# Two-layer transformer trunk with several sparse attention branches and gated feed-forward

A Trainium2 kernel in Tile, and a series of changes to it. Each change is traced through the code, then its result is given.

For each of two layers the kernel projects the normalised input through seven column chunks of `w_in`, runs compressed, windowed, indexed and dilated attention branches, applies `w_out`, and then a feed-forward block whose sums are added to the residual `xr` in SBUF. Each `mm3` product is done as three float32r products of high and low halves: `weight` loads a tile into tag `"st"`, Scalar rounds the high half into tag `"hl"`, and the low half is the remainder. Projections are Python generators in the list `dense`; `fill(n)` advances them n steps, and closures in `later` run a set number of steps after their projection has ended. Tile gives out the slots of each tag and emits the semaphores between Tensor, Vector, Scalar, GpSimd and the DMA queues.

## The inputs

The reference program's inputs, by name, type and shape:

~~~text
x: float32 [1, 256, 1024]
norm1_g: float32 [2, 1024]
w_in: float32 [2, 1024, 2615]
cmp_pos: float32 [2, 2, 32, 64]
cmp_w1: float32 [2, 2, 2048, 128]
cmp_w2: float32 [2, 2, 128, 64]
w_out: float32 [2, 1024, 1024]
norm2_g: float32 [2, 1024]
w_up: float32 [2, 1024, 5632]
conv_w: float32 [2, 3, 2816]
conv_b: float32 [2, 2816]
w_down: float32 [2, 2816, 1024]
final_g: float32 [1024]
~~~

## The kernel

This version passes the check below. Parts that the changes do not touch are left out, as marked.

~~~python
import math
from contextlib import ExitStack, nullcontext
from functools import partial
from itertools import chain, zip_longest
import numpy as np
import concourse.bass as bass
import concourse.tile as tile
from concourse import mybir
from concourse._compat import with_exitstack
F32 = mybir.dt.float32
FR = mybir.dt.float32r
BF = mybir.dt.bfloat16
AF = mybir.ActivationFunctionType
OP = mybir.AluOpType
AX = mybir.AxisListType
L = 256
D = 1024
DEPTH = 2
DFF = 2816
NEG = -1e30
GONE = -3e38
LAG = 3
AHEAD = 5
NST, NHL = 5, 8
EPS = 1e-6
C_TAB, C_CB, C_M01, C_BLK, C_SEL, C_CAUS = 0, 96, 128, 160, 168, 184
CONSTS_W = C_CAUS + 128
B_CAUS, B_DIL = 0, 256
P_N2, P_CB, P_POS, P_CW = 0, 16, 60, 124
PARAMS_W = P_CW + 132
PIECES = ((0, 384), (384, 336), (1103, 360), (719, 384), (1463, 384), (1847, 384), (2231, 384))
W_IN = {c: sum(n for _, n in PIECES[:j]) for j, (c, n) in enumerate(PIECES)}
GROUPS = ((0, 1), (2, 3), (4,), (5, 6), (7,))
CONSTB_W = B_DIL + 6 * 128
def shape_constants():
    def rope(rot):
        inv = 1.0 / (500000.0 ** (np.arange(0, rot, 2, dtype=np.float32) / np.float32(rot)))
        ang = np.arange(L, dtype=np.float32)[:, None] * inv[None, :].astype(np.float32)
        c, s = np.cos(ang).astype(np.float32), np.sin(ang).astype(np.float32)
        return np.concatenate([c, c], 1), np.concatenate([s, -s], 1)
# ... lines 41 to 61 left out
    import ml_dtypes
    return np.eye(128, dtype=np.float32), f, b.astype(ml_dtypes.bfloat16)
@with_exitstack
def trunk(ctx, tc, x, xt, w_in, cmp_w1, cmp_w2, w_out, w_up, w_down, final_g, gains, params, eye, consts_f, consts_b, out):
    nc = tc.nc
    V, S, G, PE = nc.vector, nc.scalar, nc.gpsimd, nc.tensor
    keep = ctx.enter_context(tc.tile_pool(name="keep", bufs=1))
    wst = ctx.enter_context(tc.tile_pool(name="wst", bufs=1))
    act = ctx.enter_context(tc.tile_pool(name="act", bufs=1))
    def banks(es, *layout):
        pools = {r: es.enter_context(tc.tile_pool(name="ps_" + r, bufs=n, space=bass.MemoryType.PSUM,
                                                  reuse_waits="tile")) for r, n in layout}
        return lambda r: pools[r].tile([128, 512], F32, name="b" + r, tag=r)
    turn = [0]
    def evac(o, i):
        turn[0] += 1
        if turn[0] % 2:
            S.copy(o, i)
        else:
            V.tensor_copy(o, i)
    xr = keep.tile([128, 2, D], F32, name="xr")
    ident = keep.tile([128, 128], F32, name="ident")
    cola = keep.tile([128, 16], F32, name="cola")
    nc.scalar.dma_start(cola, gains)
    zero = keep.tile([128, 256], BF, name="zero")
    V.memset(zero, 0.0)
    warm = keep.tile([128, 2], F32, name="warm")
    V.memset(warm, 0.0)
    S.activation(warm, warm, AF.Exp)
    cf = keep.tile([128, CONSTS_W], F32, name="cf")
    cb = keep.tile([128, CONSTB_W], BF, name="cb")
# ... lines 93 to 100 left out
    neghalf = keep.tile([128, 2], F32, name="neghalf")
    V.memset(neghalf, -0.5)
    cols = keep.tile([128, PARAMS_W], F32, name="cols")
    gain1 = [cola[:, 8 * i:8 * i + 8] for i in range(DEPTH)]
    gain2 = [cols[:, P_N2 + 8 * i:P_N2 + 8 * i + 8] for i in range(DEPTH)]
    colp = cols[:, P_POS:P_POS + 64].rearrange("p (l c j) -> p l c j", l=DEPTH, c=2)
    def after(ins):
        return tc.issue_after(ins) if ins else nullcontext()
    def weight(src, a, n, then=None, behind=(None, None), summed=False):
        st = wst.tile([128, 1024], F32, name="st", tag="st", bufs=NST)
        hl = wst.tile([128, 2048], FR, name="hl", tag="hl", bufs=NHL)
        sv = st[:, :a * n].rearrange("p (a n) -> p a n", a=a)
        hv, lv = (hl[:, z:z + a * n].rearrange("p (a n) -> p a n", a=a) for z in (0, 1024))
        nc.sync.dma_start(st[:, :a * n], src)
        if then:
            then()
        with after(behind[0]):
            S.copy(hv, sv)
        if summed:
            S.activation(lv, sv, AF.Copy, scale=-1.0)
            nc.gpsimd.dma_start(hl[:, 1024:1024 + a * n].bitcast(F32), st[:, :a * n], accum_op=OP.add)
            return hv, lv
        with after(behind[1]):
            V.tensor_sub(lv, sv, hv.bitcast(F32))
        return hv, lv
    def piece(w, o, p, n):
        return w[o:o + p * n].rearrange("(p n) -> p n", n=n)
    def w_in_chunk(i, c0, n, then=(None,) * 4, behind=(None, None)):
        w = piece(w_in[i], W_IN[c0] * D, 4 * 128, 2 * n)
        return [weight(w[h * 128:(h + 1) * 128], 2, n, then[h], behind, c0 > 1103 or c0 == 719) for h in range(4)]
    def rms(ss, name):
        ms = keep.tile([128, 2], F32, name=name + "m", tag="ms", bufs=2)
        r = keep.tile([128, 2], F32, name=name, tag="rstd", bufs=2)
        G.tensor_add(ms, ss[:, :, 0], ss[:, :, 1])
        G.tensor_scalar(ms, ms, 1.0 / D, EPS, op0=OP.mult, op1=OP.add)
        G.tensor_tensor(r, ms, neghalf, op=OP.pow)
        return r
    def sumsq(ss, t, n):
        junk = keep.tile([128, 512], BF, name="junk", tag="junk", bufs=1)
        return S.activation(junk, xr[:, t, n * 512:(n + 1) * 512], AF.Square, accum_out=ss[:, t, n:n + 1])
    def new_ssq():
        return keep.tile([128, 2, 2], F32, name="ssq", tag="ssq", bufs=2)
    def transposed(bank, src, gain, hi, lo, k0, nk, role="t"):
        b = bank(role)
        for j in range(nk):
            for t in range(2):
                PE.transpose(b[:, j * 256 + t * 128:j * 256 + (t + 1) * 128],
                             src[:, t, (k0 + j) * 128:(k0 + j + 1) * 128], ident)
        h, l = (z[k0 // 4][:, k0 % 4:k0 % 4 + nk, :] for z in (hi, lo))
        for j in range(nk):
            g = gain[:, k0 + j:k0 + j + 1]
            bj = b[:, j * 256:(j + 1) * 256]
            l0 = S.activation(h[:, j, :], bj, AF.Copy, scale=g)
            l1 = V.scalar_tensor_tensor(l[:, j, :], bj, g, h[:, j, :].bitcast(F32), op0=OP.mult, op1=OP.subtract)
        return l0, l1
    def act_half():
        z = act.tile([128, 4, 2, L], FR, name="ahl", tag="ahl", bufs=3)
        return z[:, :, 0, :], z[:, :, 1, :], z
    def act_pair():
        return tuple(zip(act_half(), act_half()))
    def mm3(b, ahi, alo, whi, wlo, first, last):
        PE.matmul(b, ahi, whi, start=first, stop=False)
        PE.matmul(b, ahi, wlo, start=False, stop=False)
        return PE.matmul(b, alo, whi, start=False, stop=last)
    for i in range(DEPTH):
        with ExitStack() as es:
            if i == 0:
                bank = banks(es, ("t", 2), ("d", 2), ("s", 2), ("o", 2))
            else:
                bank = banks(es, ("d", 2), ("s", 2), ("t", 2), ("o", 2))
            pj = es.enter_context(tc.tile_pool(name="pj", bufs=1, reuse_waits="tile"))
            tmp = es.enter_context(tc.tile_pool(name="tmp", bufs=2, reuse_waits="tile"))
            w2 = pj.tile([128, 2, 64], F32, name="w2")
            first = second = None
            if i == 0:
                def idle(n):
                    b = bank("d")
                    for j in range(n):
                        PE.matmul(b[:, :256], zero[:, 0:128], zero, start=j == 0, stop=j == n - 1)
                idle(20)
                xq = [tmp.tile([128, 2, L], F32, name="xq", tag="P", bufs=5) for _ in range(4)]
                nc.sync.dma_start(xq[0].rearrange("p k t -> p (k t)"), xt[0])
                ssq = new_ssq()
                hhi, hlo, hhl = act_pair()
                first, second = [], []
                def later_loads(j):
                    if j < 3:
                        nc.sync.dma_start(xq[j + 1].rearrange("p k t -> p (k t)"), xt[j + 1])
                    elif j == 3:
                        nc.sync.dma_start(ident, eye)
                    elif j == 5:
                        for t in range(2):
                            nc.sync.dma_start(xr[:, t, :], x[0, t * 128:(t + 1) * 128, :])
                    elif j == 7:
                        nc.sync.dma_start(cf, consts_f)
                for j in range(8):
                    if j < 4:
                        for b in range(2):
                            k = 2 * j + b
                            g, h = gain1[0][:, k:k + 1], hhi[k // 4][:, k % 4, :]
                            S.activation(h, xq[j][:, b], AF.Copy, scale=g)
                            V.scalar_tensor_tensor(hlo[k // 4][:, k % 4, :], xq[j][:, b], g, h.bitcast(F32),
                                                   op0=OP.mult, op1=OP.subtract)
# ... lines 204 to 207 left out
            rs8, rs16, rsh = (pj.tile([128, 2], F32, name=f"rs{j}") for j in range(3))
            def squares():
                for t in range(2):
                    sumsq(ssq, t, 0)
                    junk = pj.tile([128, 512], BF, name="junkv", tag="selb")
                    xs = xr[:, t, 512:D]
                    V.scalar_tensor_tensor(junk, xs, 1.0, xs, op0=OP.mult, op1=OP.mult, accum_out=ssq[:, t, 1:2])
            def scales():
                nonlocal rstd
                rstd = rms(ssq, "rstd")
                for r, f in ((rs8, -0.125), (rs16, 0.0625), (rsh, 0.5)):
                    last = G.tensor_scalar(r, rstd, f, None, op0=OP.mult)
                with after(last.ins):
                    if i == 0:
                        nc.gpsimd.dma_start(cols, params)
                    nc.gpsimd.dma_start(w2, cmp_w2[i].rearrange("h (c d) -> h c d", c=2))
                    if i == 0:
                        nc.gpsimd.dma_start(cb, consts_b)
            def project(c0, n, done, wh=None, role="d", lag=LAG):
                wh = wh or w_in_chunk(i, c0, n)
                bs = [bank(role), bank(role)]
                for half in range(4):
                    for t in range(2):
                        for k in range(2):
                            kk = half * 2 + k
                            q = slice(t * 128, (t + 1) * 128)
                            newest[0] = mm3(bs[t][:, :n], hhi[kk // 4][:, kk % 4, q], hlo[kk // 4][:, kk % 4, q],
                                wh[half][0][:, k, :], wh[half][1][:, k, :], kk == 0, kk == 7)
                        yield
                for t in range(2):
                    f = done(t, bs[t])
                    if f:
                        later.append([lag + t, f])
                yield
            dense, later, newest = [], [], [None]
            def fill(n=1000):
                while n and (dense or later):
                    n -= 1
                    for e in later:
                        e[0] -= 1
                    while later and later[0][0] <= 0:
                        later.pop(0)[1]()
                    while dense:
                        try:
                            next(dense[0])
                            break
                        except StopIteration:
                            dense.pop(0)
            def a_put(o, b, r, t):
                S.activation(o, b, AF.Copy, scale=r[:, t:t + 1])
            def v_put(o, b, r, t):
                V.tensor_scalar(o, b, r[:, t:t + 1], None, op0=OP.mult)
            def rope(src, dst, hw, t, e=None, twice=False):
                e = e or G
                o = 0 if hw == 8 else 32
                n = list(src.shape[:-1]) + [2 * hw]
                x1 = [slice(None)] * (len(n) - 1)
                cs, sn = tab[:, t, o:o + 2 * hw], tab[:, t, o + 2 * hw:o + 4 * hw]
                for _ in range(len(n) - 2):
                    cs, sn = cs[:, None], sn[:, None]
                p = tmp.tile(n, F32, name="rp", tag="rp")
                q = tmp.tile(n, F32, name="rq", tag="rq")
                at = lambda z, a, b: z[tuple(x1 + [slice(a, b)])]
                e.tensor_mul(p, at(src, 0, 2 * hw), cs.to_broadcast(n))
                e.tensor_mul(q, at(src, 0, 2 * hw), sn.to_broadcast(n))
                for a, b in ((0, hw), (hw, 0)):
                    u, v = at(p, a, a + hw), at(q, b, b + hw)
                    d = dst[..., a:a + hw]
                    if twice:
                        u, v = (z[:, :, None, :].to_broadcast(list(d.shape)) for z in (u, v))
                    e.tensor_add(d, u, v)
            def heads(ap, nh, d=64):
                return ap.rearrange("p (h d) -> p h d", h=nh, d=d)
            def turned(ins):
                b = bank("t")
                for j, src in enumerate(ins):
                    PE.transpose(b[:, j * 128:(j + 1) * 128], src, ident)
                return heads(b, 4, 128)[:, :len(ins), :]
            def scores(groups, qk):
                bs = [bank("s") for _ in groups]
                for j in range(max(map(len, groups))):
                    for b, segs in zip(bs, groups):
                        for t, h, o, nk in segs[j:j + 1]:
                            qa, ka = qk(t, h, nk)
                            PE.matmul(b[:, o:o + nk], qa, ka, start=True, stop=True)
                return bs
            def softmax_group(b, P, segs, mask, nm, den, col):
                for t, h, o, nk in segs:
                    c = slice(col(t, h), col(t, h) + 1)
                    V.tensor_tensor_reduce(P[:, o:o + nk], b[:, o:o + nk], mask(t, h), 1.0, 3e38, op0=OP.add,
                                           op1=OP.min, accum_out=nm[:, c])
                    S.activation(P[:, o:o + nk], P[:, o:o + nk], AF.Exp, bias=nm[:, c], scale=-1.0,
                                 accum_out=den[:, c])
            def split(o, src):
                S.copy(o[0], src)
                V.tensor_sub(o[1], src, o[0].bitcast(F32))
            def turn_P(P, n, tag="T"):
                b = bank("t")
                for j in range(n):
                    PE.transpose(b[:, j * 128:(j + 1) * 128], P[:, j * 128:(j + 1) * 128], ident)
                T = tmp.tile([128, 4, 128], F32, name="T", tag=tag, bufs={"T": 4, "P": 5}[tag])
                evac(T[:, :n, :], heads(b, 4, 128)[:, :n, :])
                return T
            def in_a_row(todo):
                last = None
                for product in chain(*zip_longest(*todo)):
                    if product:
                        with after(last):
                            last = product().ins
# ... lines 317 to 322 left out
                def product(t, hs, mv, j, nb):
                    c, p = hs[0] // 2, 64 - 64 * (hs[0] % 2)
                    return PE.matmul(acc[c // 2][p:p + 64, c % 2:c % 2 + len(hs), t, :], vv[:, 2, j, :], mv,
                                     start=t == 1 and j == 0, stop=t == 0)
# ... lines 327 to 332 left out
            def slot(t, h):
                return (h // 2, h % 2) if h < 4 or t else (2, 1)
            def pairs(src, t):
                o = 256 if t else 192
                return [src[:, 0:128], src[:, 128:256], src[:, o:o + 128]]
            def runs_of(segs):
                r = []
                for t, h, o, nk in segs:
                    if r and r[-1][0] == t and r[-1][1][0] // 4 == h // 4:
                        r[-1][1].append(h)
                    else:
                        r.append((t, [h], o, nk // 128))
                return r
            m0 = act_half()[:2]
            vv = pj.tile([128, 3, 2, 64], F32, name="vv")
            PI = pj.tile([128, 2, 360], F32, name="PI")
            def put_i(t, b):
                a_put(PI[:, t, 64:352], b[:, 64:352], rstd, t)
                a_put(vv[:, 2, t, :], b[:, 0:64], rstd, t)
                v_put(PI[:, t, 352:360], b[:, 352:360], rs16, t)
                rope(heads(PI[:, t, 64:352], 9, 32), heads(PI[:, t, 64:352], 9, 32), 4, t)
            ik = pj.tile([128, L], FR, name="ik")
            selb = pj.tile([128, 2, 256], BF, name="selb", tag="selb")
            def indexer_keys():
                kd = tmp.tile([128, 2, 4, 32], F32, name="kd", tag="Q", bufs=3)
                S.copy(kd, PI[:, :, None, 320:352].to_broadcast([128, 2, 4, 32]))
                b = bank("t")
                for t in range(2):
                    PE.transpose(b[:, t * 128:(t + 1) * 128], kd[:, t].rearrange("p a d -> p (a d)"), ident)
                S.copy(ik, b[:, :256])
                for p in (32, 96):
                    V.tensor_sub(ik[p:p + 32, :], b[p:p + 32, :256], ik[p:p + 32, :].bitcast(F32))
                yield
            def indexer(t):
                nk = 128 * (t + 1)
                per = 512 // nk
                acc = pj.tile([128, nk], F32, name=f"acc{t}")
                if t:
                    G.memset(acc[:, :128], 0.0)
                G.tensor_copy(acc[:, nk - 128:], causf)
                for g in range(2):
                    qd = tmp.tile([128, 4, 4, 32], F32, name="qd", tag="Q", bufs=3)
                    q4 = heads(PI[:, t, 64 + 128 * g:192 + 128 * g], 4, 32)
                    S.copy(qd, q4[:, :, None, :].to_broadcast([128, 4, 4, 32]))
                    b = bank("t")
                    for j in range(4):
                        PE.transpose(b[:, j * 128:(j + 1) * 128], qd[:, j].rearrange("p a d -> p (a d)"), ident)
                    iq = tmp.tile([128, 512], FR, name="iq", tag="iq", bufs=1)
                    S.copy(iq, b)
                    V.tensor_sub(iq[64:128, :], b[64:128, :], iq[64:128, :].bitcast(F32))
                    for h0 in range(0, 4, per):
                        b = bank("s")
                        for j in range(per):
                            PE.matmul(b[:, j * nk:(j + 1) * nk], iq[:, (h0 + j) * 128:(h0 + j + 1) * 128], ik[:, :nk],
                                      start=True, stop=True)
                        r = tmp.tile([128, 512], F32, name="rel", tag="Q", bufs=3)
                        S.activation(r, b, AF.Relu)
                        for j in range(per):
                            h = 352 + 4 * g + h0 + j
                            V.scalar_tensor_tensor(acc, r[:, j * nk:(j + 1) * nk], PI[:, t, h:h + 1], acc,
                                                   op0=OP.mult, op1=OP.add)
                        yield
                for k in range(8):
                    m8 = tmp.tile([128, 8], F32, name="m8", tag="m8")
                    V.max(m8, acc)
                    V.match_replace(acc, m8, acc, GONE)
                    if k % 2:
                        yield
                V.tensor_scalar(selb[:, t, :nk], acc, GONE, -NEG, op0=OP.not_equal, op1=OP.mult)
                V.tensor_tensor(selb[:, t, nk - 128:nk], selb[:, t, nk - 128:nk], causw[:, 128:256], op=OP.max)
            qbT = pj.tile([128, 2, 4, 128], F32, name="qbT")
            kbT = qbT[:, :, 3, :]
            def put_b(t, b):
                PB = tmp.tile([128, 448], F32, name="PB", tag="PX")
                a_put(PB[:, 0:320], b[:, 0:320], rs8, t)
                v_put(heads(PB[:, 320:448], 2), b[:, None, 320:384].to_broadcast([128, 2, 64]), rstd, t)
                rope(heads(PB, 7), heads(PB, 7), 8, t)
                return lambda: evac(qbT[:, t], turned(pairs(PB, t) + [PB[:, 320:448]]))
            PA = pj.tile([128, 2, 512], F32, name="PA", tag="PA")
            qcT = pj.tile([128, 2, 3, 128], F32, name="qcT", tag="qcT")
            qrT = pj.tile([128, 2, 5, 128], FR, name="qrT", tag="qrT")
            def put_a0(t, b):
                QR = tmp.tile([128, 5, 2, 64], F32, name="QR", tag="PX")
                a_put(QR, heads(b[:, 0:320], 5)[:, :, None, :].to_broadcast([128, 5, 2, 64]), rs8, t)
                v_put(PA[:, t, 0:320], b[:, 0:320], rs8, t)
                v_put(PA[:, t, 320:512].rearrange("p (a d) -> p a d", d=64)[:, 0:3:2, :],
                      b[:, None, 320:384].to_broadcast([128, 2, 64]), rstd, t)
                rope(QR[:, :, 0], QR, 8, t, V if i else G, twice=True)
                def rest():
                    evac(qcT[:, t], turned(pairs(PA[:, t], t)))
                    for h, n in ((0, 3), (3, 2)):
                        b = turned([QR[:, h + j].rearrange("p a d -> p (a d)") for j in range(n)])
                        d = qrT[:, t, h:h + n, :]
                        S.copy(d, b)
                        V.tensor_sub(d[64:128], b[64:128], d[64:128].bitcast(F32))
                return rest
            PV = pj.tile([128, 2, 256], F32, name="PV")
            ksw = pj.tile([128, 2, 2, 2, 128], FR, name="ksw")
            gate = pj.tile([128, 2, 15], F32, name="gate")
            u2 = [pj.tile([128, 128], F32, name=f"u2{c}") for c in range(2)]
            def put_a1(t, b):
                v_put(PA[:, t, 384:448], b[:, 0:64], rstd, t)
                ab = b[:, 64:320].rearrange("p (a c d) -> p a c d", a=2, c=2)
                pv = PV[:, t].rearrange("p (a c d) -> p a c d", a=2, c=2)
                a_put(pv, ab[:, :, 0:1, :].to_broadcast([128, 2, 2, 64]), rstd, t)
                rope(pv, pv, 8, t, V if i else G)
                a_put(vv[:, 0:2, t, :], ab[:, :, 1, :], rstd, t)
                S.activation(gate[:, t], b[:, 320:335], AF.Tanh, scale=rsh[:, t:t + 1])
                def rest():
                    b = turned([PA[:, t, 320:448], PA[:, t, 384:512], PV[:, t, 0:128], PV[:, t, 128:256]])
                    for c in range(2):
                        for p in range(2):
                            q = slice(64 * p, 64 * p + 64)
                            V.tensor_copy(u2[c][q, t * 64:(t + 1) * 64], b[q, (c + p) % 2, p::2])
                    split([ksw[:, z, :, t, :] for z in range(2)], b[:, 2:4, :])
                return rest
            qT = pj.tile([128, 2, 3, 128], F32, name="qdT")
            kT = pj.tile([128, 3, 2, 128], F32, name="kdT")
            vd = pj.tile([128, 2, 384], F32, name="vd")
            def put_qk(r, dst):
                def put(t, b):
                    P_ = tmp.tile([128, 384], F32, name="PC", tag="PX")
                    a_put(P_, b[:, :384], r(), t)
                    rope(heads(P_, 6), heads(P_, 6), 8, t)
                    return lambda: evac(dst(t), turned([P_[:, a * 128:(a + 1) * 128] for a in range(3)]))
                return put
            dense += [project(0, 384, put_a0, first, lag=LAG + 2 * (i == 0)),
                      project(384, 336, put_a1, second, role="s", lag=LAG + (i == 0)),
                      project(1103, 360, put_i),
                      project(719, 384, put_b),
                      project(1463, 384, put_qk(lambda: rs8, lambda t: qT[:, t])),
                      project(1847, 384, put_qk(lambda: rstd, lambda t: kT[:, :, t, :])),
                      project(2231, 384, lambda t, b: a_put(vd[:, t, :], b[:, :384], rstd, t))]
            if i == 0:
                squares()
            scales()
            fill(18 + AHEAD + (i == 0))
            V.tensor_scalar(gate, gate, 0.5, 0.5, op0=OP.mult, op1=OP.add)
            gt = gate.rearrange("p t (h c) -> p t h c", c=3)
            oa = []
            def accumulator():
                return [bank("o").rearrange("p (c t q) -> p c t q", c=2, t=2) for _ in range(2)]
            def compressed():
                raw2 = []
                for c in range(2):
                    r = pj.tile([128, 17, 16], F32, name=f"raw{c}", tag=f"raw{c}")
                    G.memset(r[:, 0:16, 15], 0.0)
                    G.memset(r[:, 16], 0.0)
                    V.tensor_tensor(r[:, 0:16, 0:15],
                                    bass.AP(tensor=u2[c].tensor, offset=u2[c].offset,
                                            ap=[u2[c].ap[0], [1, 16], [8, 15]]),
                                    colp[:, i, c, :, None].to_broadcast([128, 16, 15]), op=OP.add)
                    raw2.append(r.rearrange("p j n -> p (j n)"))
                hs_ = []
                for c in range(2):
                    w1 = wst.tile([128, 16, 128], F32, name="w1", tag="hl", bufs=NHL)
                    nc.sync.dma_start(w1.rearrange("p j h -> p (j h)"), cmp_w1[i, c])
                    hb = bank("o")
                    for j in range(16):
                        PE.matmul(hb[32 * (j % 4):32 * (j % 4) + 32, 0:128], raw2[c][:, 16 * j:16 * j + 32], w1[:, j],
                                  start=j < 4, stop=j > 11)
                    yield
                    o = tmp.tile([128, 128], F32, name="hsum", tag="hsum")
                    V.tensor_copy(o, hb[:, 0:128])
# ... lines 497 to 501 left out
                hx = pj.tile([128, 32], F32, name="hx")
                V.tensor_copy(hx, hb[:, :32])
                h3 = pj.tile([128, 32], F32, name="h3")
# ... lines 505 to 509 left out
                hid = pj.tile([128, 2, 16], F32, name="hid")
                V.scalar_tensor_tensor(hid.rearrange("p c n -> p (c n)"), h3, 1.0, hx, op0=OP.add, op1=OP.mult)
                vb = bank("o")
                w2k = pj.tile([128, 2, 64], F32, name="w2k")
                G.tensor_copy(w2k, w2[:, 0, None, :].to_broadcast([128, 2, 64]))
                PE.matmul(vb[:, 0:16], w2k.rearrange("p a d -> p (a d)"), hid[:, 0, :], start=True, stop=True)
                hr = pj.tile([128, 5, 16], F32, name="hr")
                V.tensor_copy(hr, hid[:, 1, None, :].to_broadcast([128, 5, 16]))
                PE.matmul(vb[:80, 64:128], hr.rearrange("p h n -> p (h n)"), w2[:, 1, :], start=True, stop=True)
                kbd = pj.tile([128, 2, 16], F32, name="kbd")
# ... lines 520 to 522 left out
                vbd = pj.tile([80, 5, 64], F32, name="vbd")
# ... lines 524 to 532 left out
                sc = pj.tile([128, 2, 5, 16], F32, name="sc")
                V.tensor_tensor(sc, sb[:, :160].rearrange("p (t h n) -> p t h n", t=2, h=5),
                                cbias[:, :, None, :].to_broadcast([128, 2, 5, 16]), op=OP.add)
                cm = pj.tile([128, 2, 5], F32, name="cm")
# ... lines 537 to 540 left out
                cden = pj.tile([128, 2, 5], F32, name="cden")
                V.tensor_reduce(cden, sc, axis=AX.X, op=OP.add)
                V.tensor_scalar(cden, cden, 1e-30, None, op0=OP.max)
                cfac = pj.tile([128, 2, 5], F32, name="cfac")
# ... lines 545 to 548 left out
                pcT = pj.tile([80, 2, 128], F32, name="pcT")
# ... lines 550 to 559 left out
            def caus_bias(t, h):
                return causw[:, 0 if t else 128:256]
            def indexed(acc):
                nm = pj.tile([128, 12], F32, name="nm")
                den, rec = (pj.tile([128, 4, 3], F32, name=z) for z in ("den", "rec"))
                def qk(t, h, nk):
                    j, p = slot(t, h)
                    return qbT[64 * p:64 * p + 64, t, j, :], kbT[64 * p:64 * p + 64, :nk // 128, :]
                def part(ps):
                    values_t([(segs, turn_P(P, sum(z[3] for z in segs) // 128)) for segs, P in ps], acc)
                ready = []
                for g, segs in enumerate(G5):
# ... lines 572 to 574 left out
                    P = tmp.tile([128, 512], F32, name="P", tag="P", bufs=5)
# ... lines 576 to 588 left out
            def both():
                nm, den, rec = (pj.tile([128, 8, 4], F32, name=z) for z in ("nms", "dens", "recs"))
                GN = [[(1, 0)], [(1, 1)], [(1, 2)], [(1, 3)], [(1, 4)], [(0, 4)], [(0, 0), (0, 1)], [(0, 2), (0, 3)]]
                ready = []
                def values():
# ... lines 594 to 601 left out
                    def product(t, h, j, mv):
                        return PE.matmul(oa[0][h // 4][64 * (h % 2):64 * (h % 2) + 64, h // 2 % 2, t, :],
                                         vv[:, j // (t + 1), j % (t + 1), :], mv, start=False,
                                         stop=(t, h, j) in ((0, 0, 1), (0, 1, 1), (1, 4, 3)))
                    in_a_row([[partial(product, *r) for r in z] for z in todo[::-1]])
                    yield
                for g, segs in enumerate(GN):
                    b = bank("s")
                    P = tmp.tile([128, 512], F32, name="P", tag="P", bufs=5)
                    for x, (t, h) in enumerate(segs):
                        for z in range(2):
                            if t:
                                o, k = b, ksw[:, z].rearrange("p a t c -> p (a t c)")
                            else:
                                o, k = heads(b[:, x * 256:x * 256 + 256], 2, 128), ksw[:, z, :, 0, :]
                            PE.matmul(o, qrT[:, t, h, :], k, start=z == 0, stop=z == 1)
                    n = 0
                    for x, (t, h) in enumerate(segs):
                        for a in range(2):
                            nk = 128 * (t + 1)
                            o = slice(x * 256 + a * nk, x * 256 + (a + 1) * nk)
                            V.tensor_tensor_reduce(P[:, o], b[:, o], caus_bias(t, h), 1.0, 3e38, op0=OP.add,
                                                   op1=OP.min, accum_out=nm[:, g, n:n + 1])
                            S.activation(P[:, o], P[:, o], AF.Exp, bias=nm[:, g, n:n + 1], scale=-1.0,
                                         accum_out=den[:, g, n:n + 1])
                            n += 1
                    V.reciprocal(rec[:, g, :n], den[:, g, :n])
                    t, h = segs[0]
                    V.tensor_mul(rec[:, g, :n].rearrange("p (h c) -> p h c", c=2),
                                 rec[:, g, :n].rearrange("p (h c) -> p h c", c=2), gt[:, t, h:h + n // 2, 1:3])
                    for k in range(n):
                        o = slice(k * 128 * (t + 1), (k + 1) * 128 * (t + 1))
                        if k % 2:
                            S.activation(P[:, o], P[:, o], AF.Copy, scale=rec[:, g, k:k + 1])
                        else:
                            V.tensor_scalar(P[:, o], P[:, o], rec[:, g, k:k + 1], None, op0=OP.mult)
                    ready.append((segs, P))
                    yield
                    if g % 4 == 3:
                        yield from values()
            xs_ = chain(compressed(), both())
            ys_ = chain(indexer_keys(), indexer(1), indexer(0))
            for n, _ in enumerate(xs_):
                fill(2)
                if n:
                    next(ys_, None)
            for _ in ys_:
                fill(1)
            split([z[:, 0:2, :] for z in m0], oa[0][0].rearrange("p c t q -> p c (t q)"))
            split([z[0:64, 2, :] for z in m0], oa[0][1][0:64, 0].rearrange("p t q -> p (t q)"))
            ob = accumulator()
            for _ in indexed(ob):
                fill(1)
            fill()
            m1 = act_half()[:2]
            ob = [o.rearrange("p c t q -> p c (t q)") for o in ob]
# ... lines 658 to 660 left out
            split([z[64:128, 0, :] for z in m1], ob[1][64:128, 0])
            mhi, mlo = zip(m0, m1)
            ssq = new_ssq()
            def out_part(*groups):
                ks = sum(groups, ())
                for n in range(2):
                    bs, ws = [bank("d"), bank("d")], {}
                    def products(t, g):
                        q = slice(t * 128, (t + 1) * 128)
                        for k in g:
                            mm3(bs[t], mhi[k // 4][:, k % 4, q], mlo[k // 4][:, k % 4, q], ws[g][0][:, k - g[0]],
                                ws[g][1][:, k - g[0]], k == ks[0], k == ks[-1])
                    for g in groups:
                        ws[g] = weight(piece(w_out[i], (8 * n + g[0]) * 128 * 512, 128, len(g) * 512), len(g), 512)
                        if g in groups[:-2]:
                            for t in range(2):
                                products(t, g)
                            yield
                    for t in range(2):
                        for g in groups[-2:]:
                            products(t, g)
                        xs = xr[:, t, n * 512:(n + 1) * 512]
                        V.tensor_tensor(xs, bs[t], xs, op=OP.add)
                        yield
            dense.append(out_part(*GROUPS[:3]))
            nm = pj.tile([128, 12], F32, name="nmd")
            den = pj.tile([128, 12], F32, name="dend")
            ob = accumulator()
            Pd = [pj.tile([128, 2, 384], F32, name=f"Pd{g}", tag=z) for g, z in enumerate(("PA", "qcT", "qrT"))]
            def qk(t, h, nk):
                p = 64 * (h % 2)
                return qT[p:p + 64, t, h // 2, :], kT[p:p + 64, h // 2, :nk // 128, :]
            def dil_bias(t, h):
                return dilw[h // 2][:, 0 if t else 128:256]
            for g in range(3):
                two = [[(0, h, 0, 128), (1, h, 128, 256)] for h in (2 * g, 2 * g + 1)]
# ... lines 697 to 699 left out
            mm_ = pj.tile([128, 2, 2], F32, name="mmd")
            V.tensor_reduce(mm_, nm4, axis=AX.X, op=OP.min)
            fac = pj.tile([128, 2, 3, 2], F32, name="facd")
# ... lines 703 to 705 left out
            zz = pj.tile([128, 2, 3, 2], F32, name="zz")
            V.tensor_mul(zz, fac, den.rearrange("p (t g h) -> p t g h", t=2, g=3))
            zs = pj.tile([128, 2, 2], F32, name="zs")
            V.tensor_reduce(zs, zz.rearrange("p t g h -> p t h g"), axis=AX.X, op=OP.add)
            V.reciprocal(zs, zs)
            V.tensor_tensor(fac, fac, zs[:, :, None, :].to_broadcast([128, 2, 3, 2]), op=OP.mult)
            fill(1)
            Ts = []
            for g in range(3):
# ... lines 715 to 722 left out
            def product(g, p, j):
                h = 2 * g + p
                return PE.matmul(ob[g // 2][64 * p:64 * p + 64, g % 2, j:2, :], vd[:, j, h * 64:(h + 1) * 64],
                                 Ts[g][p][:, 2 * j:2 + j, :], start=j == 0, stop=j == 1)
# ... lines 727 to 734 left out
            def half2(n):
                for k0 in (0, 2):
                    last = transposed(bank, xr, gain2[i], hhi, hlo, 4 * n + k0, 2)
                for t in range(2):
                    sumsq(ssq, t, n)
                return [z.ins for z in last]
# ... lines 741 to 744 left out
            R = keep.tile([128, 2, L], F32, name="R", tag="R", bufs=1)
# ... lines 746 to 751 left out
            R = R.rearrange("p a c -> p (a c)")
        with ExitStack() as es:
            order = ("n0", "n1", "u0", "u1") if i == 0 else ("n0", "u0", "n1", "u1")
            bank = banks(es, *((r, 2) for r in order))
            mp = es.enter_context(tc.tile_pool(name="mp", bufs=2, reuse_waits="tile"))
            dn = {}
            NF = DFF // 256
            hs = {}
            def up(f):
# ... lines 761 to 767 left out
                bs, sums = {}, [mp.tile([128, 2, L], F32, name=n, tag=n) for n in ("sa", "su")]
                for au, s, ks in order:
# ... lines 770 to 777 left out
                    if ks[-1] == 7:
                        cross = mp.tile([128, L], F32, name="cross", tag="cross", bufs=4)
                        S.copy(cross, o[:, L:])
                        V.tensor_tensor(sums[au][:, s], o[:, :L], cross, op=OP.add)
                        if s == 1 and au == 0:
                            a = mp.tile([128, 512], F32, name="a", tag="a")
                            V.tensor_mul(a, sums[0].rearrange("p s t -> p (s t)"), R)
                c = mp.tile([128, 512], F32, name="c", tag="c")
# ... lines 786 to 793 left out
                th = mp.tile([128, 512], F32, name="th", tag="th")
# ... lines 795 to 797 left out
                u = mp.tile([128, 2, L], F32, name="u", tag="u")
                h_hi = mp.tile([128, 2, L], FR, name="h_hi", tag="h_hi")
                h_lo = mp.tile([128, 2, L], FR, name="h_lo", tag="h_lo")
# ... lines 801 to 805 left out
            for n in range(2):
                for t in range(2):
                    dn[n, t] = bank(f"n{n}")
            def down(fs, which, part=slice(0, 512), into=None):
                for n, t in which:
                    f1 = NF - 3 if i == DEPTH - 1 and (n, t) == (1, 1) and into is None else NF - 1
                    for f in fs:
                        h_hi, h_lo, wd = hs[f]
                        for s in range(2):
                            wh, wl = wd[s]
                            q, c = slice(t * 128, (t + 1) * 128), slice(n * 512 + part.start, n * 512 + part.stop)
                            mm3(dn[n, t] if into is None else into, h_hi[:, s, q], h_lo[:, s, q], wh[:, 0, c], wl[:, 0, c],
                                f == (0 if into is None else fs[0]) and s == 0, f == f1 and s == 1)
            def add(n, t, part=slice(0, 512), b=None):
                xs = xr[:, t, n * 512 + part.start:n * 512 + part.stop]
                V.tensor_tensor(xs, dn[n, t] if b is None else b, xs, op=OP.add)
                return xs
# ... lines 823 to 846 left out
            fg = wst.tile([128, D], F32, name="fg", tag="st", bufs=NST)
            nc.gpsimd.dma_start(fg, bass.AP(tensor=final_g.tensor, offset=final_g.offset, ap=[[0, 128], [1, D]]))
            add(1, 1)
            for t in range(2):
                m = [keep.tile([128, 1], F32, name=f"fin{j}{t}") for j in range(3)]
                sq = keep.tile([128, 3], F32, name=f"fins{t}")
                r = keep.tile([128, 1], F32, name=f"finr{t}")
                y = mp.tile([128, D], F32, name="y", tag="y", bufs=2)
                pieces = [(0, 0, 512), (1, 0, 512)] if t == 0 else [(0, 0, 512), (1, 0, 256), (1, 256, 512)]
                for j, (n, a, b) in enumerate(pieces):
# ... lines 857 to 861 left out
                    junk = keep.tile([128, 512], BF, name="junk", tag="junk", bufs=1)
# ... lines 863 to 895 left out
def kernel(**inputs):
# ... lines 897 to 903 left out
    for name, a in given:
        arrays[f"in_{name}_dram"] = a
        args.append(nc.dram_tensor(f"in_{name}_dram", a.shape, mybir.dt.from_np(a.dtype), kind="ExternalInput").ap())
    args.append(nc.dram_tensor("out_0_dram", (1, L, D), F32, kind="ExternalOutput").ap())
# ... lines 908 to 912 left out
~~~

## The check

Each version is built for the chip and then run in the instruction-level simulator with its race detector on. The run must end, and the outputs must be finite and agree with the reference within bounds. A version can fail by a data race (a PSUM bank conflict among them), a semaphore race, a deadlock, NaN or inf, wrong values, a read of memory that it has not written, or a refusal by the build. The simulator fills memory that was never written with NaN and refuses most reads of bytes that still belong to an earlier tile. Tile gives a tile its slot at its first write; tiles of one tag take their slots in the order in which the code first writes them, while other ready work may be reordered; a deadlock over slots is found when the kernel is built.

## Change 1, to the kernel above

This one passes the check and is taken as given; a later change starts from it.

~~~diff
--- before.py
+++ after.py
@@ -456,8 +456,8 @@
                     rope(heads(P_, 6), heads(P_, 6), 8, t)
                     return lambda: evac(dst(t), turned([P_[:, a * 128:(a + 1) * 128] for a in range(3)]))
                 return put
-            dense += [project(0, 384, put_a0, first, lag=LAG + 2 * (i == 0)),
-                      project(384, 336, put_a1, second, role="s", lag=LAG + (i == 0)),
+            dense += [project(0, 384, put_a0, first, lag=LAG + 3 * (i == 0)),
+                      project(384, 336, put_a1, second, role="s", lag=LAG + 2 * (i == 0)),
                       project(1103, 360, put_i),
                       project(719, 384, put_b),
                       project(1463, 384, put_qk(lambda: rs8, lambda t: qT[:, t])),
~~~

## Change 2, to the kernel above

~~~diff
--- before.py
+++ after.py
@@ -127,7 +127,7 @@
         return w[o:o + p * n].rearrange("(p n) -> p n", n=n)
     def w_in_chunk(i, c0, n, then=(None,) * 4, behind=(None, None)):
         w = piece(w_in[i], W_IN[c0] * D, 4 * 128, 2 * n)
-        return [weight(w[h * 128:(h + 1) * 128], 2, n, then[h], behind, c0 > 1103 or c0 == 719) for h in range(4)]
+        return [weight(w[h * 128:(h + 1) * 128], 2, n, then[h], behind) for h in range(4)]
     def rms(ss, name):
         ms = keep.tile([128, 2], F32, name=name + "m", tag="ms", bufs=2)
         r = keep.tile([128, 2], F32, name=name, tag="rstd", bufs=2)
@@ -417,7 +417,7 @@
                 v_put(PA[:, t, 0:320], b[:, 0:320], rs8, t)
                 v_put(PA[:, t, 320:512].rearrange("p (a d) -> p a d", d=64)[:, 0:3:2, :],
                       b[:, None, 320:384].to_broadcast([128, 2, 64]), rstd, t)
-                rope(QR[:, :, 0], QR, 8, t, V if i else G, twice=True)
+                rope(QR[:, :, 0], QR, 8, t, V, twice=True)
                 def rest():
                     evac(qcT[:, t], turned(pairs(PA[:, t], t)))
                     for h, n in ((0, 3), (3, 2)):
~~~

The change computes the low halves of every `w_in_chunk` weight with `V.tensor_sub` in place of the accumulating DMA for some chunks, and runs the `QR` rope on Vector at both depths. Two things are to be checked: whether each `lv` equals `sv` minus `hv` before `mm3` reads it, and whether Vector's in-order stream can always advance given the slots of `st`, `hl`, `rp` and `rq`.

`w_in_chunk` now leaves `summed` at `False`, so every call reaches `V.tensor_sub(lv, sv, hv.bitcast(F32))`. `sv` comes from the sync DMA and `hv` from `S.copy(hv, sv)`. With `n` at most 384, `hv` covers columns 0 to 767 of `hl` and `lv` columns 1024 to 1791, so they do not overlap. Tile's read-after-write edges run from DMA to copy, subtraction and `mm3`; the products read the finished difference.

Each `weight` call issues both readers of its `st` tile, so the tile five writes later waits only on earlier code. `hl` has 8 slots and a chunk takes 4. At depth 0 the weights written at `fill` step 11 wait on the products of steps 1 to 4, those of step 16 on steps 6 to 9, and those of step 21 on steps 11 to 14.

A `rope` call writes one `rp` and one `rq` tile and issues their readers, two `e.tensor_add`, itself; with two slots, a later call waits on adds already issued. Every wait of Vector points to earlier code, so its stream advances.

Verdict: it passes the check.

Result: the version passed the check.

## Change 3, on top of change 1

~~~diff
--- before.py
+++ after.py
@@ -106,7 +106,7 @@
     colp = cols[:, P_POS:P_POS + 64].rearrange("p (l c j) -> p l c j", l=DEPTH, c=2)
     def after(ins):
         return tc.issue_after(ins) if ins else nullcontext()
-    def weight(src, a, n, then=None, behind=(None, None), summed=False):
+    def weight(src, a, n, then=None, behind=(None, None)):
         st = wst.tile([128, 1024], F32, name="st", tag="st", bufs=NST)
         hl = wst.tile([128, 2048], FR, name="hl", tag="hl", bufs=NHL)
         sv = st[:, :a * n].rearrange("p (a n) -> p a n", a=a)
@@ -116,10 +116,6 @@
             then()
         with after(behind[0]):
             S.copy(hv, sv)
-        if summed:
-            S.activation(lv, sv, AF.Copy, scale=-1.0)
-            nc.gpsimd.dma_start(hl[:, 1024:1024 + a * n].bitcast(F32), st[:, :a * n], accum_op=OP.add)
-            return hv, lv
         with after(behind[1]):
             V.tensor_sub(lv, sv, hv.bitcast(F32))
         return hv, lv
@@ -127,7 +123,7 @@
         return w[o:o + p * n].rearrange("(p n) -> p n", n=n)
     def w_in_chunk(i, c0, n, then=(None,) * 4, behind=(None, None)):
         w = piece(w_in[i], W_IN[c0] * D, 4 * 128, 2 * n)
-        return [weight(w[h * 128:(h + 1) * 128], 2, n, then[h], behind, c0 > 1103 or c0 == 719) for h in range(4)]
+        return [weight(w[h * 128:(h + 1) * 128], 2, n, then[h], behind) for h in range(4)]
     def rms(ss, name):
         ms = keep.tile([128, 2], F32, name=name + "m", tag="ms", bufs=2)
         r = keep.tile([128, 2], F32, name=name, tag="rstd", bufs=2)
@@ -356,13 +352,13 @@
             def indexer_keys():
                 kd = tmp.tile([128, 2, 4, 32], F32, name="kd", tag="Q", bufs=3)
                 S.copy(kd, PI[:, :, None, 320:352].to_broadcast([128, 2, 4, 32]))
+                yield
                 b = bank("t")
                 for t in range(2):
                     PE.transpose(b[:, t * 128:(t + 1) * 128], kd[:, t].rearrange("p a d -> p (a d)"), ident)
                 S.copy(ik, b[:, :256])
                 for p in (32, 96):
                     V.tensor_sub(ik[p:p + 32, :], b[p:p + 32, :256], ik[p:p + 32, :].bitcast(F32))
-                yield
             def indexer(t):
                 nk = 128 * (t + 1)
                 per = 512 // nk
@@ -417,7 +413,7 @@
                 v_put(PA[:, t, 0:320], b[:, 0:320], rs8, t)
                 v_put(PA[:, t, 320:512].rearrange("p (a d) -> p a d", d=64)[:, 0:3:2, :],
                       b[:, None, 320:384].to_broadcast([128, 2, 64]), rstd, t)
-                rope(QR[:, :, 0], QR, 8, t, V if i else G, twice=True)
+                rope(QR[:, :, 0], QR, 8, t, V, twice=True)
                 def rest():
                     evac(qcT[:, t], turned(pairs(PA[:, t], t)))
                     for h, n in ((0, 3), (3, 2)):
@@ -435,7 +431,7 @@
                 ab = b[:, 64:320].rearrange("p (a c d) -> p a c d", a=2, c=2)
                 pv = PV[:, t].rearrange("p (a c d) -> p a c d", a=2, c=2)
                 a_put(pv, ab[:, :, 0:1, :].to_broadcast([128, 2, 2, 64]), rstd, t)
-                rope(pv, pv, 8, t, V if i else G)
+                rope(pv, pv, 8, t, V)
                 a_put(vv[:, 0:2, t, :], ab[:, :, 1, :], rstd, t)
                 S.activation(gate[:, t], b[:, 320:335], AF.Tanh, scale=rsh[:, t:t + 1])
                 def rest():
@@ -466,7 +462,7 @@
             if i == 0:
                 squares()
             scales()
-            fill(18 + AHEAD + (i == 0))
+            fill(18 + AHEAD + 2 * (i == 0))
             V.tensor_scalar(gate, gate, 0.5, 0.5, op0=OP.mult, op1=OP.add)
             gt = gate.rearrange("p t (h c) -> p t h c", c=3)
             oa = []
@@ -631,10 +627,7 @@
                                  rec[:, g, :n].rearrange("p (h c) -> p h c", c=2), gt[:, t, h:h + n // 2, 1:3])
                     for k in range(n):
                         o = slice(k * 128 * (t + 1), (k + 1) * 128 * (t + 1))
-                        if k % 2:
-                            S.activation(P[:, o], P[:, o], AF.Copy, scale=rec[:, g, k:k + 1])
-                        else:
-                            V.tensor_scalar(P[:, o], P[:, o], rec[:, g, k:k + 1], None, op0=OP.mult)
+                        V.tensor_scalar(P[:, o], P[:, o], rec[:, g, k:k + 1], None, op0=OP.mult)
                     ready.append((segs, P))
                     yield
                     if g % 4 == 3:
~~~

The change drops the `summed` path, moves ropes and `P` scaling to Vector, lengthens the depth-0 `fill`, and moves the yield of `indexer_keys` ahead of its transposes. Two things are to be checked: whether `kd` keeps its `"Q"` slot until transposed and `ik` is complete before `indexer` multiplies by it, and whether Vector's `lv` subtractions leave `st` and `hl` slots free in write order.

`S.copy(kd, ...)` takes one of three `"Q"` slots, then the generator yields. The next `next(ys_, None)` resumes the same generator: both `PE.transpose` of `kd`, `S.copy(ik, b[:, :256])` over 128 partitions, then two `V.tensor_sub` over partitions 32 to 63 and 96 to 127. Only when it ends does `chain` start `indexer(1)`, which writes `qd`. Tile releases `kd` after all its accessors, so its slot outlasts the yield. The products with `ik[:, :nk]` come later in the code and are ordered behind all three writes of `ik`.

Each `weight` call now issues both readers of its `st` tile, `S.copy` and `V.tensor_sub`, so the tile five writes later waits only on earlier code. `hl` has 8 slots, 4 per chunk. At depth 0, weights written at `fill` step 11 wait on products of steps 1 to 4, step 16 on 6 to 9, step 21 on 11 to 14. `fill` runs 25 steps, and the first `w1` takes a slot of chunk 719, whose products are issued in steps 16 to 19. No subtraction waits on later work.

Verdict: it passes the check.

Result: the version passed the check.

## Change 4, on top of change 3

~~~diff
--- before.py
+++ after.py
@@ -82,6 +82,9 @@
     xr = keep.tile([128, 2, D], F32, name="xr")
     ident = keep.tile([128, 128], F32, name="ident")
     cola = keep.tile([128, 16], F32, name="cola")
+    nc.sync.dma_start(xr[:, 0, 0:512], x[0, 0:128, 0:512])
+    nc.scalar.dma_start(xr[:, 1, 0:512], x[0, 128:256, 0:512])
+    nc.sync.dma_start(ident, eye)
     nc.scalar.dma_start(cola, gains)
     zero = keep.tile([128, 256], BF, name="zero")
     V.memset(zero, 0.0)
@@ -167,7 +170,7 @@
             pj = es.enter_context(tc.tile_pool(name="pj", bufs=1, reuse_waits="tile"))
             tmp = es.enter_context(tc.tile_pool(name="tmp", bufs=2, reuse_waits="tile"))
             w2 = pj.tile([128, 2, 64], F32, name="w2")
-            first = second = None
+            first, squares = None, [None, None]
             if i == 0:
                 def idle(n):
                     b = bank("d")
@@ -352,13 +355,13 @@
             def indexer_keys():
                 kd = tmp.tile([128, 2, 4, 32], F32, name="kd", tag="Q", bufs=3)
                 S.copy(kd, PI[:, :, None, 320:352].to_broadcast([128, 2, 4, 32]))
-                yield
                 b = bank("t")
                 for t in range(2):
                     PE.transpose(b[:, t * 128:(t + 1) * 128], kd[:, t].rearrange("p a d -> p (a d)"), ident)
                 S.copy(ik, b[:, :256])
                 for p in (32, 96):
                     V.tensor_sub(ik[p:p + 32, :], b[p:p + 32, :256], ik[p:p + 32, :].bitcast(F32))
+                yield
             def indexer(t):
                 nk = 128 * (t + 1)
                 per = 512 // nk
~~~

The change adds early loads of half of `xr` and of `ident`, replaces the initial `first = second = None`, and moves the yield of `indexer_keys` back to its end. Two things are to be checked: whether the early and later loads of `xr` and `ident` are ordered with each other and their readers, and whether `second` in each `DEPTH` pass yields that layer's live weight tiles.

Three DMAs now write `xr[:, 0, 0:512]`, `xr[:, 1, 0:512]` and `ident` at the start. `later_loads` writes `ident` again at `j == 3` and all of `xr` at `j == 5`, from the same `eye` and `x`. The Trainium skill's page "DMA: Bandwidth & Descriptors" says that only a completion semaphore orders two DMAs; Tile's write-after-write edges emit those waits, and both loads bring equal bytes. This place holds.

The new line `first, squares = None, [None, None]` no longer assigns `second`, and `def squares():` rebinds the other name before its call. At `i == 0`, `first, second = [], []` and the loop over `range(8)`, whose end is left out, fill `second` with the weight pairs that `project` indexes as `wh[half]`. At `i == 1` that block is not entered, so `second` is still that list.

`wh = wh or w_in_chunk(i, c0, n)` then loads nothing. Both layers use width 336, so shapes match, and Tile releases a tile only after all its accessors, so the tiles still hold layer 0. Layer 1's `put_a1` builds `PV`, `ksw` and `gate` from layer 0's weights: finite but wrong numbers.

Verdict: it gives wrong values.

Result: the version gave wrong values.

~~~text
output 0 (1, 256, 1024): relative error 2.091e-01 (under 2e-2 is asked for); farthest at (0, 1, 891): -4.205214500427246 for 2.355276346206665
~~~
